# A change to a kernel

A Trainium2 kernel in raw Bass. Each change is traced through the code before it is run; then its result is given, and at the end why.

## The inputs

From the reference program:

~~~python
D_MODEL = 1024
BATCH = 1
SEQ = 512
DEPTH = 1
MEM_LEN = 256
RET_HEADS = 4
RET_HEAD_DIM = 128
RET_WIDTH = RET_HEADS * RET_HEAD_DIM
DIFF_HEADS = 4
DIFF_HALF_DIM = 64
DIFF_V_DIM = 2 * DIFF_HALF_DIM
DIFF_WIDTH = DIFF_HEADS * DIFF_V_DIM
MIX_WIDTH = RET_WIDTH + DIFF_WIDTH
IN_COLS = 4 * RET_WIDTH + 3 * DIFF_WIDTH
MEM_HEADS = 4
MEM_HEAD_DIM = D_MODEL // MEM_HEADS
D_FF = 2816
CHUNK = 128
Q_BLOCK = 128
EPS = 1e-6
NEG_BIG = -1e30
NEG_INF = -1e30
BIG = 1e30
NSA_HEADS = 16
NSA_GROUPS = 4
NSA_HPG = NSA_HEADS // NSA_GROUPS
NSA_DH = 64
NSA_SCALE = NSA_DH ** -0.5
CMP_BLOCK = 32
CMP_STRIDE = 16
CMP_HIDDEN = 128
SEL_BLOCK = 64
SEL_TOPK = 16
N_LOCAL_FORCED = 2
WINDOW = 512
SEL_QBLOCK = 32
WIN_QBLOCK = 128
ML_HEADS = 4
ML_DH = 128
ML_CHUNK = 64
CONV_WIDTH = 4
MEM_DH = 128
MEM_SCALE = MEM_DH ** -0.5
D_FF_2 = -(-8 * D_MODEL // (3 * 256)) * 256
N_BRANCH = 3
NSA_Q = NSA_HEADS * NSA_DH
NSA_KV = NSA_GROUPS * NSA_DH
ML_W = ML_HEADS * ML_DH
def setup_inputs(seed=0):
    out = dict(first_inputs(seed))
    for name, value in second_inputs(seed + 1).items():
        if name != "x":
            out[name + "_2"] = value
    return out
def setup_inputs(seed=0):
    import zlib
    import numpy as np
    out = dict(_drawn_inputs(seed))
    spreads = {}
    factors = {'norm_ffn1': 3.304,
     'ret_norm': 5.545,
     'diff_q_norm': 4.184,
     'diff_k_norm': 4.155,
     'diff_norm': 3.497,
     'norm_mem_q': 8.0,
     'norm_mem_kv': 8.0,
     'mem_q_norm': 8.0,
     'mem_k_norm': 8.0,
     'norm_ffn2': 6.054,
     'cmp_pe_k_2': 64.0,
     'ml_conv_b_2': 28.545,
     'g_mem_2': 5.377,
     'cmp_w1_k_2': 5.018,
     'cmp_w2_k_2': 5.064,
     'cmp_pe_v_2': 8.0,
     'ml_head_g_2': 8.0}
    for name, (base, spread) in spreads.items():
        noise = np.random.default_rng([zlib.crc32(name.encode()), seed]).standard_normal(out[name].shape)
        drawn = base * np.exp(spread * noise) if base else spread * noise
        out[name] = __import__('jax').numpy.asarray(drawn.astype(out[name].dtype))
    for name, factor in factors.items():
        out[name] = (out[name] * factor).astype(out[name].dtype)
    return out
~~~

## The kernel

This version passes the check below. Parts that the changes do not touch are left out, as marked.

~~~python
from contextlib import ExitStack, contextmanager
import numpy as np
import concourse.bass as bass
from concourse import mybir
F32 = mybir.dt.float32
F32R = mybir.dt.float32r
ACT = mybir.ActivationFunctionType
ALU = mybir.AluOpType
AX = mybir.AxisListType
P = 128
D = 1024
T = 512
# ... lines 13 to 20 left out
HEADS = 4
# ... lines 22 to 26 left out
RING = 4
# ... lines 28 to 50 left out
FFN_UP = dict(products=4, splits=4, highs=4, free0=2, free1=2)
DOWN = len(CHUNKS) * KD
FFN_DOWN = dict(products=DOWN, splits=DOWN, highs=DOWN, hhis=KF, hlos=KF, squares=KD, sums=KD,
                **{f"free{b}": 1 for b in range(8)})
OUT_X = dict(products=8, splits=8, highs=8, hhis=KD, hlos=KD, xs=8, squares=8, sums=8)
OUT_Z = dict(products=8, splits=8, highs=8, hhis=KD, hlos=KD, free0=4, free1=4, squares=8, sums=8)
# ... lines 57 to 59 left out
MIX = dict(products=36, splits=36, highs=36, free0=8, free1=8, free2=7, free3=2, free4=25, free5=25, free6=17, free7=9,
# ... lines 61 to 65 left out
MEM1 = dict(products=6, splits=2, highs=2, free0=2, free1=1, free2=1, stats=2, free3=2, sqs=2, rcp=2, rinv=2,
# ... lines 67 to 69 left out
CMP = dict(products=4, splits=4, highs=4, free0=2, free1=2, dve=2, acts=2, stats=2, free3=2, turned=2, free6=2)
NP = NJ // 2
NSA = dict(products=4, splits=4, highs=4, free0=1, free1=1, free2=1, free3=1 + NP, heads=1, twins=1,
# ... lines 73 to 76 left out
ML = dict(products=4, splits=4, highs=4, free0=2, free1=1, free2=1, heads=1, dve=15, convs=2, exps=4, scores=4, free4=2,
          free5=2, outs=1, turned=1, free6=1, free7=1, sqs=1, stats=1, free3=1, rcp=1, rinv=1, cats=1)
MEM2 = dict(products=3, splits=1, highs=1, free0=1, free1=1, free2=1, scores=4, free4=2, free5=2, negmax=4, exps=4,
            dve=4, probs=4, turned=4, free6=4, outs=1, free7=1)
MERGE = dict(products=6, splits=3, highs=3, free0=3, free1=3, dve=2)
# ... lines 82 to 90 left out
def slots_used(panels):
    return panels if panels <= SLOTS else RING
# ... lines 93 to 99 left out
    def at(self, name, more=0):
        value = self.base.get(name, 0) + more
        if self.turn is not None and self.events.get(name, 0):
            value = self.turn * self.events[name] + value
        return value
# ... lines 105 to 117 left out
def build(nc, xT, memT, mem2T, par, con, tab, headtab, w8, w7, w4, gatew, cmpw1, cmpw2, outT):
    with ExitStack() as ctx:
# ... lines 120 to 133 left out
        slot = [sb(f"slot{s}", KD, P) for s in range(RING)]
# ... lines 135 to 242 left out
        highs = sem("panel_high_parts")
        splits = sem("panels_split")
# ... lines 245 to 248 left out
        def _(sp):
# ... lines 250 to 252 left out
            before = RING
            for phase, (turns, events, ktiles) in enumerate(STREAM):
# ... lines 255 to 257 left out
                if events is MIX:
                    at = panel[8]
                    for p in range(36):
                        sp.wait_ge(products, n.at("products", p + 1 - RING))
                        dst, i, d = slot[p % RING][:, :, :], (p - 8) // 5, (p - 8) % 5
# ... lines 263 to 272 left out
                        sp.dma_start(dst, src).then_inc(loaded[p % RING], 16)
                    panel[8] += 36
                    before = RING
# ... lines 276 to 289 left out
                        sp.dma_start(slot[s][:, 0:k, :], src).then_inc(loaded[s], 16)
                for k in per:
                    panel[k] += per[k] * (turns - first)
                before = c
            n.past(ADD_Z_LAST)
            done = TOTAL["xs"] - KD
            for k in range(KD):
                sp.wait_ge(xs, done + k + 1)
                sp.dma_start(outT[k], x[:, k, :]).then_inc(stored, 16)
            sp.wait_ge(stored, 16 * KD)
        @block.gpsimd
        def _(pool):
            n = Counts()
            for z in (pc[:, :, :], nought):
                last = pool.memset(z, 0.0)
            last.then_inc(zeros_set, 1)
            def clear_sum(stat):
                pool.wait_ge(stats, n.at("stats", stat))
                pool.memset(ssum[:, :], 0.0).then_inc(cleared, 1)
            def add_square(k, parity, width=T):
                pool.wait_ge(squares, n.at("squares", k + 1))
                pool.wait_ge(sums, n.at("sums", k))
                pool.tensor_tensor(ssum[:, 0:width], ssum[:, 0:width], sq[:, parity, 0:width],
                                   ALU.add).then_inc(sums, 1)
            def sum_tiles(stat, width=T):
                clear_sum(stat)
                pool.wait_ge(cleared, n.at("cleared", 1))
                for k in range(KD):
                    add_square(k, k % 2, width)
            def split(nth, j, product=None, kt=KD, load=1):
                if product != "act":
                    pool.wait_ge(loaded[j], 16 * n.at(f"loads{j}", load))
                    pool.wait_ge(products, n.at("products", product))
                w, (high, low) = slot[j][:, 0:kt, :], (parts[nth % 2][:, c, 0:kt, :] for c in range(2))
                if product != "act":
                    pool.tensor_tensor(high, w, nought.unsqueeze(2).to_broadcast([P, KD, P]), ALU.add).then_inc(highs, 1)
                pool.wait_ge(highs, n.at("highs", nth + 1))
                pool.tensor_tensor(low, w, high.bitcast(F32), ALU.subtract).then_inc(splits, 1)
            def split_turns(turns, events, panels, last=None, between=None):
                with n.turns(pool, turns, events) as i:
                    for nth, j in enumerate(panels):
                        split(nth, j, "act" if last is None else last[nth] if nth < 2 else panels[nth - 2] + 1)
                        if nth == 1 and between is not None:
                            between(i)
            def cleared_before_turns():
                clear_sum(0)
                n.past(CLEAR)
                pool.wait_ge(cleared, n.at("cleared"))
            def ffn(memory=False):
                if memory:
                    for j in range(4):
                        if j == 2:
                            sum_tiles(0, M)
                            n.past(SQUARES)
                        split(j, j, "act")
                    n.past(FFN_UP)
                split_turns(KF // 2 - memory, FFN_UP, range(4))
                if memory:
                    n.past(MEM_NORM)
                for q in range(DOWN):
                    if q == 2:
                        cleared_before_turns()
                    split(q, q % RING, "act", CHUNKS[q // KD])
                    if q >= DOWN - 6:
                        add_square(q - DOWN + 6, q % 2)
                for k in range(6, KD):
                    add_square(k, k % 2)
                n.past(FFN_DOWN)
            def out_product(events):
                cleared_before_turns()
                for q in range(KD):
                    split(q, q % RING, "act")
                    if q >= 2:
                        add_square(q - 2, q % 2)
                for k in range(KD - 2, KD):
                    add_square(k, k % 2)
                n.past(events)
            sum_tiles(0)
            n.past(SQUARES)
            n.past(NORM)
# ... lines 370 to 376 stand in the diff
            clear_sum(0)
            pool.wait_ge(cleared, n.at("cleared", 1))
            for p in range(30, 36):
                split(p, p % RING, "act")
                add_square(p - 30, p % 2)
            for k in range(KD - 2, KD):
                add_square(k, k % 2)
            n.past(MIX)
            n.past(NORM)
            split_turns(HEADS, MEM1, (2, 3), (-3, -2))
            out_product(OUT_X)
            n.past(NORM)
            ffn(True)
            sum_tiles(1)
            n.past(RESCALE)
            n.past(NORM)
            n.past(GATES)
            for j in range(4):
                split(j, j, j - 1 if j >= 2 else 0)
            n.past(CMP)
            pool.wait_ge(free[3], n.at("free3"))
            pool.wait_ge(free[6], n.at("free6"))
            def group_gates(i):
                pool.wait_ge(outs, n.at("outs"))
                pool.wait_ge(probs, n.at("probs"))
                pool.wait_ge(acts, n.at("acts"))
                pool.tensor_copy(kc2[:, :], kc_all.rearrange("p (g b) -> p g b", g=GROUPS)[:, bass.ds(i, 1), :].rearrange("p a b -> p (a b)"))
                pool.tensor_copy(vb[:, :, :].rearrange("p a b -> p (a b)"),
                                 vb_all[:, bass.ds(i, 1), :].rearrange("p a b -> p (a b)"))
                pool.tensor_copy(ggate[:, :, :], gates[:, :, bass.ds(i * 12, 12)]).then_inc(heads, 1)
            split_turns(GROUPS, NSA, range(4), (-1, 0), group_gates)
            n.past(SPREAD)
            split_turns(HEADS, ML, range(4), (0, 0))
            with n.turns(pool, HEADS, MEM2):
                split(0, 0, -1)
            split_turns(KD, MERGE, (0, 2, 4))
            out_product(OUT_Z)
            sum_tiles(1)
            n.past(ADD_Z)
            n.past(NORM)
            ffn()
        @block.tensor
        def _(pe):
            n = Counts()
            def panel(j, out, moving, stationary_tokens=False, k0=0, ks_=KD, start=True, stop=True, load=1):
                pe.wait_ge(loaded[j], 16 * n.at(f"loads{j}", load))
                if stationary_tokens:
                    for t in range(moving.shape[2] // P):
                        for k in range(ks_):
                            mm = pe.matmul(out(t), moving[:, k, t * P:(t + 1) * P], slot[j][:, k, :],
                                           start=(k == 0), stop=(k == ks_ - 1))
                else:
                    for k in range(ks_):
                        mm = pe.matmul(out, slot[j][:, k, :], moving[:, k0 + k, :],
                                       start=(start and k == 0), stop=(stop and k == ks_ - 1))
                mm.then_inc(products, 1)
            def h_panel(nth, out, stationary_tokens=False, ready=None, between=None, moving=(hhi, hlo),
                        kt=KD, start=True, stop=True):
                high, low = (parts[nth % 2][:, c, :, :] for c in range(2))
                mhi, mlo = moving
                pe.wait_ge(splits, n.at("splits", nth + 1))
                if stationary_tokens:
                    for t in range(TT):
                        tokens = slice(t * P, (t + 1) * P)
                        if t >= 1 and between is not None:
                            between(t)
                        for k in range(KD):
                            pe.matmul(out(t), mhi[:, k, tokens], high[:, k, :], start=(k == 0), stop=False)
                            pe.matmul(out(t), mhi[:, k, tokens], low[:, k, :], start=False, stop=False)
                            mm = pe.matmul(out(t), mlo[:, k, tokens], high[:, k, :], start=False, stop=(k == KD - 1))
                else:
                    for k in range(kt):
                        if ready is not None:
                            pe.wait_ge(hhis, ready - kt + k + 1)
                        pe.matmul(out, high[:, k, :], mhi[:, k, :], start=(start and k == 0), stop=False)
                        pe.matmul(out, low[:, k, :], mhi[:, k, :], start=False, stop=False)
                    if between is not None:
                        between()
                    for k in range(kt):
                        if ready is not None:
# ... lines 457 to 532 left out
            def values(p, banks, ready=None):
                q, (high, low) = p % 4, (parts[p % 2][:, c, :, :] for c in range(2))
                pe.wait_ge(splits, n.at("splits", p + 1))
# ... lines 536 to 555 left out
            def dense(p, a, b):
                out, (high, low) = bank[(p - 8) % 3][:, :], (parts[p % 2][:, c, :, :] for c in range(2))
                if a == 0:
                    pe.wait_ge(splits, n.at("splits", p + 1))
# ... lines 560 to 630 left out
            for i in range(HEADS):
                q, k, rq, rk, rg = range(8 + 5 * i, 13 + 5 * i)
# ... lines 633 to 667 left out
                dense(rq, 0, 5)
                column_sums(NORM_K[i], halves)
                dense(rq, 5, 11)
                spread(NORM_K[i], 2)
                dense(rq, 11, 17)
                paired_scores(i, 0)
                dense(rq, 17, 24)
                paired_scores(i, 1)
                dense(rk, 0, 8)
                paired_scores(i, 2)
                dense(rk, 8, 11)
                turn_row(i, 0)
                dense(rk, 11, 19)
                paired_scores(i, 3)
                dense(rk, 19, 22)
                turn_row(i, 1)
                dense(rk, 22, 24)
                dense(rg, 0, 8)
                turn_row(i, 2)
                dense(rg, 8, 18)
                turn_row(i, 3)
                dense(rg, 18, 23)
                paired_out(i)
                dense(rg, 23, 24)
            def late(p, a, b, low_parts=False):
                out, (high, low) = bank[(p - 8) % 3][:, :], (parts[p % 2][:, c, :, :] for c in range(2))
                if a == 0 and not low_parts:
                    pe.wait_ge(splits, n.at("splits", p + 1))
# ... lines 696 to 994 left out
        def _(act):
# ... lines 996 to 1015 left out
            def high_part(nth, j, product, load=1, kt=KD):
                act.wait_ge(loaded[j], 16 * n.at(f"loads{j}", load))
                if product is not None:
                    act.wait_ge(products, n.at("products", product))
                act.activation(parts[nth % 2][:, 0, 0:kt, :], slot[j][:, 0:kt, :], ACT.Copy).then_inc(highs, 1)
            def out_product(source, written, count, events, square_of):
                for q in range(2):
                    high_part(q, q, 0)
# ... lines 1024 to 1026 left out
                for q in range(2, KD):
                    high_part(q, q % RING, q - 1, load=1 + q // RING)
# ... lines 1029 to 1039 left out
            def norm(ffn=False):
                if ffn:
                    for u in range(2):
                        high_part(u, u, u - RING if n.base.get("products", 0) else None)
# ... lines 1044 to 1048 left out
            def ffn_up():
                for part in EARLY:
                    last = part == EARLY[-1]
                    with n.turns(act, part[0], FFN_UP):
                        for u in range(2):
                            if u == 0:
                                high_part(2, 2, 1)
                            elif not last:
                                high_part(4, 0, 3, load=2)
# ... lines 1058 to 1060 left out
                            if u == 0:
                                high_part(3, 3, 2)
                            elif not last:
                                high_part(5, 1, 4, load=2)
                    act.wait_ge(free[1], n.at("free1"))
                    for k in part[1]:
                        act.activation(stores[0][0][:, k, :], hid[:, k, :], ACT.Copy).then_inc(hhis, 1)
            def x_square_down(m):
                act.wait_ge(free[m], n.at(f"free{m}", 1))
                square(m, m % 2, x[:, m, :])
            def z_square_down(m):
                act.wait_ge(products, n.at("products", DOWN - KD + m + 1))
                square(m, m % 2, bank[m][:, :])
                copy(big8[:, m, :], bank[m][:, :], m)
            def ffn_down(square_of, memory=False):
                def hidden_highs(c, since=0, until=None):
                    k0 = sum(CHUNKS[:c])
                    for k in range(since, until or CHUNKS[c]):
                        act.activation(stores[c % 2][0][:, k, :], hid[:, k0 + k, :], ACT.Copy).then_inc(hhis, 1)
                high_part(0, 0, -1, kt=CHUNKS[0])
                high_part(1, 1, 0, kt=CHUNKS[0])
                n.past(CLEAR)
                for q in range(2, DOWN):
                    high_part(q, q % RING, q - 1, load=1 + q // RING, kt=CHUNKS[q // KD])
                    if q == 2 and memory:
                        root(0)
                        n.past(MEM_NORM)
                    if q == 3:
                        act.wait_ge(free[1], n.at("free1"))
                        hidden_highs(1, 0, 4)
                    if q == 4:
                        hidden_highs(1, 4)
                    if q == KD + 2:
                        hidden_highs(2)
                    if q == 2 * KD + 2:
                        hidden_highs(3)
                    if q >= DOWN - 6:
                        square_of(q - DOWN + 6)
                for k in range(6, KD):
                    square_of(k)
                n.past(FFN_DOWN)
            def ffn_of_memory(loads):
                act.wait_ge(mem_loaded, 16 * loads)
                for k in range(KD):
                    square(k, k % 2, memh[:, k, :])
                n.past(SQUARES)
                ffn_up()
                ffn_down(x_square_down, memory=True)
            def exponential(k, width):
                act.wait_ge(negmaxs, n.at("negmax", k + 1))
                act.activation(ex[:, k % 3, 0:width], sc[:, k % 2, 0:width], ACT.Exp, bias=negmax[:, k % 2:k % 2 + 1],
                               accum_out=esum[:, k % 3:k % 3 + 1]).then_inc(exps, 1)
            def place_turned(k, i, blocks):
                act.wait_ge(turned, n.at("turned", k + 1))
                copy(PT[:, 0:blocks, i * P:(i + 1) * P],
                     bank[6][:, 0:blocks * P].rearrange("p (a b) -> p a b", a=blocks), 6)
            act.wait_ge(x_loaded, 16)
            for k in range(KD):
                square(k, k % 2, x[:, k, :], first=True)
            n.past(SQUARES)
            norm(ffn=True)
            ffn_of_memory(1)
            norm()
            def head_squares(v, b, out, gain):
                if v >= 2:
                    act.wait_ge(stats, n.at("stats", v))
                act.activation(sqh[:, v % 2, :], bank[b][:, :], ACT.Square).then_inc(sqs, 1)
                copy(out, bank[b][:, :], b, gain)
            def head_root(v, w=1):
                act.wait_ge(rcp, n.at("rcp", v + 1))
                if w == 2:
                    act.activation(rinv[:, :].rearrange("p (a b) -> p a b", b=64),
                                   ms[:, 0:8].unsqueeze(2).to_broadcast([P, 8, 64]), ACT.Sqrt).then_inc(rinvs, 1)
                else:
                    act.activation(root_ms[:, 0:4], ms[:, 0:4], ACT.Sqrt).then_inc(rinvs, 1)
            def row_exponentials(i, row):
                act.wait_ge(negmaxs, n.at("negmax", 4 * i + row + 1))
                for m in range(2):
                    a, width = 2 * (row % 2) + m, (row + 1) * P
                    act.activation(exm[a][:, 0:width], scm[a][:, 0:width], ACT.Exp, bias=negmax4[:, a:a + 1],
                                   accum_out=esum[:, a:a + 1]).then_inc(exps, 1)
            def load_decay(i):
                act.dma_start(decay, headtab[i]).then_inc(decays, 16)
            def load_slope(i):
# ... lines 1145 to 1150 stand in the diff
            act.wait_ge(dves, n.at("dve", 2))
            act.wait_ge(stats, n.at("stats", 1))
            act.activation(le, bank[3][:, 0:2], ACT.Exp).then_inc(free[3], 1)
            act.wait_ge(products, n.at("products", 8))
            for t in range(TT):
                copy(vd[:, t, :], bank[4 + t][:, :], 4 + t)
            for i in range(HEADS):
                q, k, rq, rk, rg = range(8 + 5 * i, 13 + 5 * i)
                if i >= 1:
# ... lines 1160 to 1170 stand in the diff
                    load_decay(i)
                    head_squares(NORM_R[i - 1], 7, hid[:, i - 1, :], params[:, C_RET:C_RET + 1])
# ... lines 1173 to 1184 stand in the diff
                row_exponentials(i, 2)
# ... lines 1186 to 1191 stand in the diff
                place_turned(4 * i + 2, 2, 3)
                place_turned(4 * i + 3, 3, 4)
            i = HEADS - 1
            rg = 12 + 5 * i
            act.wait_ge(outs, n.at("outs", 2 * i + 1))
            head_squares(NORM_D[i], 7, hid[:, i + HEADS, :], dn_gain)
            act.wait_ge(products, n.at("products", rg + 1))
            act.wait_ge(cats, n.at("cats", i))
            act.activation(silu[:, 0, :], bank[(rg - 8) % 3][:, :], ACT.Silu).then_inc(free[(rg - 8) % 3], 1)
            high_tile(0)
            head_root(NORM_D[i])
            for k in LATE[1:]:
                high_tile(k)
            act.wait_ge(outs, n.at("outs", 2 * i + 2))
            head_squares(NORM_R[i], 7, hid[:, i, :], params[:, C_RET:C_RET + 1])
            head_root(NORM_R[i])
            act.wait_ge(normed, n.at("normed", NORM_D[i] + 1))
            high_tile(7)
            act.wait_ge(cats, n.at("cats", HEADS))
            high_tile(3)
            for p in range(30, 36):
                high_part(p, p % RING, p - 1, load=1 + p // RING)
                x_square(p - 30)
            for k in range(KD - 2, KD):
                x_square(k)
            n.past(MIX)
            norm()
            with n.turns(act, HEADS, MEM1) as i:
                act.wait_ge(products, n.at("products", 2))
                act.wait_ge(stats, n.at("stats"))
                act.activation(sqh[:, 0, :], bank[0][:, :], ACT.Square).then_inc(sqs, 1)
                root(0)
                for c in range(2):
                    act.wait_ge(products, n.at("products", c + 3))
                    act.wait_ge(stats, n.at("stats", 1))
                    mm = act.activation(sqh[:, c, :], bank[1 + c][:, :], ACT.Square)
                mm.then_inc(sqs, 1)
                root(1)
                act.wait_ge(products, n.at("products", 6))
                copy(vs[:, :], bank[0][:, :], 0)
                for s in range(TT + 2):
                    if s < TT:
                        exponential(s, M)
                    if s >= 2:
                        place_turned(s - 2, s - 2, MT)
                for c in range(2):
                    act.wait_ge(outs, n.at("outs", c + 1))
                    copy(hid[:, bass.ds(i * 2 + c, 1), :].rearrange("p a t -> p (a t)"), bank[7][:, :], 7)
            act.dma_start(memh[:, :, :], mem2T).then_inc(mem_loaded, 16)
            n.past(CLEAR)
            out_product(hid, free[7], n.at("free7"), OUT_X, x_square)
            norm(ffn=True)
            ffn_of_memory(2)
            act.wait_ge(products, n.at("products"))
            act.dma_start(w1c[:, :, :], cmpw1).then_inc(cmp_loaded, 16)
            root(0)
            for k in range(KD):
                act.wait_ge(xs, n.at("xs", k + 1))
                square(k, k % 2, x[:, k, :])
            n.past(RESCALE)
            norm()
            act.wait_ge(outs, n.at("outs", 1))
            copy(gate_rows, bank[7][0:GATE_COLS, :], 7)
            act.wait_ge(gates_made, 1)
            g4 = bank[2][:, 0:TT * GATE_COLS].rearrange("p (t c) -> p t c", t=TT)
            act.activation(gates[:, :, :], g4[:, :, 0:48], ACT.Sigmoid).then_inc(acts, 1)
            act.wait_ge(free[2], n.at("free2", 1))
            act.activation(lf[:, 3, :, :], ifp[:, :, 4:8], ACT.Abs).then_inc(acts, 1)
            act.wait_ge(acts, 2)
            act.activation(lf[:, 3, :, :], lf[:, 3, :, :], ACT.Exp, scale=-1.0).then_inc(acts, 1)
            act.wait_ge(acts, 3)
            act.activation(lf[:, 3, :, :], lf[:, 3, :, :], ACT.Ln, bias=1.0).then_inc(acts, 1)
            def place_group(g):
                act.wait_ge(products, n.at("products", g + 1))
                copy(kvc[:, g, :], bank[g % 2][:, :], g % 2)
            for g in (0, 1):
                place_group(g)
            act.wait_ge(free[3], n.at("free3", 1))
            act.activation(rows[0:4, 3, :], rows[0:4, 2, :], ACT.Exp, scale=-1.0).then_inc(acts, 1)
            n.past(GATES)
# ... lines 1272 to 1376 left out
            high_part(0, 0, -1)
            for last in (False, True):
                with n.turns(act, 1 if last else KD - 1, MERGE):
                    high_part(1, 2, -3)
                    for j in range(3):
                        if j == 1:
                            high_part(2, 4, 1)
                        if j == 2 and not last:
                            high_part(0, 0, 5, load=2)
# ... lines 1386 to 1850 left out
    I = {k: _np.asarray(v) for k, v in inputs.items()}
# ... lines 1852 to 1941 left out
~~~

## The check

Each version is built for the chip and then run in the instruction-level simulator with its race detector on. The run must end, and the outputs must be finite and agree with the reference within bounds. A version can fail by a data race, a semaphore race, a deadlock, NaN or inf, wrong values, a read of memory that it has not written, or a refusal by the build. The simulator fills memory that was never written with NaN and refuses most reads of bytes that still belong to an earlier tile. The race detector takes semaphore waits and drains, with what follows from them, as order. Queue order serves between TensorE's matmuls and transposes, except in the row-tile case below; on another engine it does not order a compute instruction's write after an earlier compute instruction's read, whatever the distance. It also counts as data races, when nothing orders them, two engines on one PSUM bank and 32-partition quadrant, reads included; two matmuls from different row tiles of one tiling mode into one bank and quadrant; and two Pool instructions in which different Q7 cores both read or both write the same 16 partitions, the cores being counted from each operand's start partition. A wait on an engine's compute instruction covers its earlier compute instructions. Most reads of SBUF or PSUM bytes last written under another tensor's name are refused, padding included.

## Change 1, to the kernel above

~~~diff
--- before.py
+++ after.py
@@ -370,7 +370,7 @@
             ffn(True)
             n.past(NORM)
             for p in range(30):
-                split(p, p % RING, p - 1, load=1 + p // RING)
+                split(p, p % RING, "act" if 10 <= p < 28 else p - 1, load=1 + p // RING)
             for a, k in enumerate(LATE[3:]):
                 pool.wait_ge(hhis, n.at("hhis", LATE.index(k) + 1))
                 pool.tensor_tensor(hlo[:, k, :], hid[:, k, :], hhi[:, k, :].bitcast(F32), ALU.subtract).then_inc(plows, 1)
@@ -1145,6 +1145,8 @@
                 act.dma_start(strip, headtab[HEADS + i]).then_inc(strips, 16)
             def high_tile(k):
                 act.activation(hhi[:, k, :], hid[:, k, :], ACT.Copy).then_inc(hhis, 1)
+            def dense_high(p):
+                high_part(p, p % RING, p - 1, load=1 + p // RING)
             act.wait_ge(products, n.at("products"))
             load_slope(0)
             load_decay(0)
@@ -1160,11 +1162,13 @@
                     act.wait_ge(products, n.at("products", rg - 5 + 1))
                     act.wait_ge(cats, n.at("cats", i - 1))
                     copy(silu[:, 0, :], bank[(rg - 5 - 8) % 3][:, :], (rg - 5 - 8) % 3)
+                    dense_high(k)
                     act.wait_ge(outs, n.at("outs", 2 * (i - 1) + 1))
                     head_squares(NORM_D[i - 1], 7, hid[:, i - 1 + HEADS, :], dn_gain)
                     head_root(NORM_D[i - 1])
                 act.wait_ge(products, n.at("products", q + 1))
                 head_squares(NORM_Q[i], (q - 8) % 3, qs[:, 0, :], params[:, C_DQ:C_DQ + 1])
+                dense_high(rq)
                 head_root(NORM_Q[i], 2)
                 if i >= 1:
                     act.wait_ge(outs, n.at("outs", 2 * (i - 1) + 2))
@@ -1173,12 +1177,14 @@
                     head_root(NORM_R[i - 1])
                 act.wait_ge(products, n.at("products", k + 1))
                 head_squares(NORM_K[i], (k - 8) % 3, ks[:, 0, :], params[:, C_DK:C_DK + 1])
+                dense_high(rk)
                 head_root(NORM_K[i], 2)
                 if i >= 1:
                     act.wait_ge(free[(rg - 5 - 8) % 3], n.at(f"free{(rg - 5 - 8) % 3}", 1 + (rg - 5 - 8) // 3 + 1))
                     act.activation(silu[:, 0, :], silu[:, 0, :], ACT.Silu).then_inc(gated, 1)
                 act.wait_ge(products, n.at("products", rq + 1))
                 copy(qs[:, 1, :], bank[(rq - 8) % 3][:, :], (rq - 8) % 3)
+                dense_high(rg)
                 row_exponentials(i, 0)
                 row_exponentials(i, 1)
                 place_turned(4 * i, 0, 1)
@@ -1186,6 +1192,8 @@
                 place_turned(4 * i + 1, 1, 2)
                 act.wait_ge(products, n.at("products", rk + 1))
                 copy(ks[:, 1, :], bank[(rk - 8) % 3][:, :], (rk - 8) % 3)
+                if i + 1 < HEADS:
+                    dense_high(rk + 2)
                 row_exponentials(i, 3)
                 if i + 1 < HEADS:
                     load_slope(i + 1)
~~~

### Trace

1. The hunks in order.
 - Pool `split` loop: for p 10..27 the product argument becomes `"act"`, so Pool no longer writes `parts[p%2][:,0]`. Semaphores touched: `highs`, `loaded`, `products`.
 - ScalarE helper `dense_high(p)`: `high_part` on `slot[p%4]`, with product p-1 and load 1+p//4.
 - i>=1: `dense_high(k)` after the silu copy.
 - `dense_high(rq)` after the NORM_Q squares.
 - `dense_high(rk)` after the NORM_K squares.
 - `dense_high(rg)` after the `qs[:,1]` copy.
 - i<3: `dense_high(rk + 2)` after the `ks[:,1]` copy.

2. Coverage. i=0 has q,k,rq,rk,rg = 8..12, and ScalarE produces 10, 11, 12, 13. i=1 (13..17) gives 14, 15, 16, 17, 18. i=2 gives 19..23. i=3 (23..27) gives 24..27, with no `rk + 2`. That is 18 panels, 10..27, each once and ascending, matching `10 <= p < 28`. With Pool on 0..9 and 28, 29, and ScalarE on 30..35, the total is 36, equal to `MIX` `highs=36`.

3. Loads and slots. Panel 10 uses slot 2, load 3 (after 2 and 6); panel 27 uses slot 3, load 7. SP refills after `products` reaches p+1-4: panel 14 over slot 2 waits for 11, so panel 10's product is done, and behind it `splits` 11 and both reads of the slot. Closed.

4. Overwriting `parts`. The high part of p lands where p-2 was. Its readers are Pool's low subtraction of p-2, which precedes `splits` p-1, and TensorE panel p-2. `high_part` waits for `products` p-1, behind both. For p=10 that is 9, panel 8 finished. Closed. The operation is an ACT.Copy from SBUF to SBUF, as `high_part` already does for 30..35.

5. Can a new wait close a cycle? `dense_high(rg)` at i=0 needs products 11, just awaited as `rq+1`. `dense_high(13)` needs 12, awaited as `rk+1`, and precedes `row_exponentials(i, 3)`; TensorE uses panel 13 only after rg, panel 12. `dense_high(14)` needs 13, awaited as `rg-5+1`. Panels rq and rk get their highs before ScalarE waits for their products. No cycle shows in printed lines; the start of TensorE's head loop (633 to 667) is left out.

6. Does each `highs` wait still name one set of increments? At 27 to 28, Pool's low of 27 waits for highs 28, and Pool's high of 28 follows it. All ScalarE increments through 27 are therefore complete. Inside 10..27 only ScalarE increments, in ascending order. Closed there.

7. The change of writer at 9 to 10. Pool, p=9: `pool.wait_ge(products, ... 8)`, then `tensor_tensor(high, ...).then_inc(highs, 1)`, then `pool.wait_ge(highs, ... 10)`, then the low subtraction reading `high`. ScalarE, p=10: awaits `products` q+1 = 9, does the squares, then `high_part(10, 2, 9, load=3)`, which increments `highs`. Does products 9 imply that Pool's high of 9 finished? Panel 8 needs `splits` 9, Pool's low of 8. The high of 9 comes after that low in Pool's queue, so `splits` 9 does not cover it. `loaded[2]` for panel 10 follows products 7, no help.

8. So once panel 8 is done, `highs` stands at 9 with two increments unordered: Pool's for 9 and ScalarE's for 10. Either can bring it to 10. If ScalarE's does, Pool's low of 9 passes while its own high is unfinished; the Trainium skill's GPSIMD engine reference says completion gates what waits on the semaphore and does not hold back the next Pool instruction. Does ScalarE wait on something later in Pool's queue? Printed waits of this phase before `dense_high(10)` are `products` 0, `dve` 2, `stats` 1, `products` 8 and 9, and possibly a `stats` wait in `head_squares`. None names `splits` 10 or a Pool instruction after the high of 9. Panel 8's 24 matmuls probably outlast that copy, but that is timing, not an order.

9. Compare the old change of writer at 29 to 30. After `split(29)` Pool makes low tiles with `plows`. The output products use all tiles of `hlo`, so completion of panel 28 appears to depend on Pool work after the high of 29; the body of `late` is partly left out. ScalarE's high of 30 waits for products 29. Panel 8 in the dense section reads nothing Pool makes after high 9, so that protection is absent at the new boundary.

10. Weighing. Coverage, slot reuse and overwrites close, and no cycle appears. The fault is the wait for `highs` 10, which increments from two engines can meet. Values likely stay right on the simulated schedule, and the data hazard on `parts[1]` follows from the same ambiguous count. The forecast is a semaphore race at panel 9, unless an unseen line orders the two.

Verdict before the run: it fails with a semaphore race (chance of passing: 9 in 100).

### Result

The version failed with a semaphore race.

~~~text
SemaphoreRace: Activation (I-8209) increments semaphore 154:panel_high_parts from 86 to 87 and is not ordered after Pool (I-1074)'s wait for it >= 86, which can be met by Pool (I-1072) (incremented it to 86) and also by this update: on hardware the wait may pass after either.
~~~

## Trying a fix

Steps 7 and 8 found it. The earlier FFN adds 44 + 32 = 76 highs: I-1072 is Pool's high of panel 9, I-1074 waits for 76 + 10 = 86, and I-8209 is `dense_high(10)`. ScalarE needs `splits` 10 first.

~~~diff
--- before.py
+++ after.py
@@ -1147,4 +1147,6 @@
                 act.activation(hhi[:, k, :], hid[:, k, :], ACT.Copy).then_inc(hhis, 1)
             def dense_high(p):
+                if p == 10:
+                    act.wait_ge(splits, n.at("splits", 10))
                 high_part(p, p % RING, p - 1, load=1 + p // RING)
             act.wait_ge(products, n.at("products"))
~~~

`splits` 10 is signalled by Pool's low of panel 9, which follows the wait for `highs` 10, so ScalarE's increment comes after that wait. Pool reaches this low with load 9's data and product 8, needing nothing from `dense_high(10)`, so no cycle arises. From 10 to 27 ScalarE's increments are ordered, and Pool's high of 28 follows its wait for 28. The remaining risk is a second fault in the left-out head loop or a later check. Chance of passing: 88 in 100.

The patched version passed the check.

The run confirms that waiting for `splits` 10 closes the reported race and that no cycle or second fault appears, left-out lines included; it was not run on a chip. The patch cures the fault. It gives up the overlap of ScalarE's high of panel 10 with Pool's low of panel 9, and keeps all 18 moved panels. "load 9's data" means panel 9's load, load 3 of slot 1. The wait for `splits` 10 is enough, but the rule does not need that one: a ScalarE wait for `highs` 10 before `dense_high(10)` can be met only by Pool's high of panel 9, so it too would order ScalarE's increment after the increments that Pool's wait counted.

## Why change 1 failed

An increment that a wait did not count is safe when ordered after that wait, or after the increments it counted; the race detector's message applies this. Before the change Pool's own wait stood between its two highs. The count is truly ambiguous on a chip, but harm is unclear: both panel 9 operations cover the same partitions, and panel 8's matmuls probably outlast the copy.

The trace in hindsight. The verdict before the run was right, and steps 7 and 8 decided it. The failing run settled step 10's doubt about an unseen line at this boundary: none orders the two. Step 5's freedom from a cycle rested partly on left-out lines, and the patched version's pass supports it. Step 9 leaned on the part of `late` left out; the message does not blame that boundary, and the patched version passes with it unchanged.

To carry over. When production of a counted event moves from one engine to another, check at the hand-over that the new engine's first increment is ordered after the wait that the old engine's last increment is meant to meet, or after the increments which that wait counts. An order after the consumer of an earlier item alone may give neither.
